# A change to a kernel

A Trainium2 kernel in Tile. Each change is traced through the code before it is run; then its result is given, and at the end why.

## The inputs

From the reference program:

~~~python
D_MODEL = 1024
BATCH = 1
SEQ = 4096
DEPTH = 2
N_HEADS = 16
N_KV_HEADS = 4
HEAD_DIM = 64
GROUP = N_HEADS // N_KV_HEADS
ATTN_WIDTH = N_HEADS * HEAD_DIM
KV_WIDTH = N_KV_HEADS * HEAD_DIM
WINDOW = 128
BLOCK = 128
ATTN_IN = 2 * ATTN_WIDTH + 2 * KV_WIDTH
POOL_WIDTH = D_MODEL
POOL_WINDOWS = (2, 4, 8, 16)
N_POOL_GROUPS = len(POOL_WINDOWS)
POOL_GC = POOL_WIDTH // N_POOL_GROUPS
POOL_IN = 2 * POOL_WIDTH
N_MIXERS = 2
N_A = (DEPTH + 1) // 2
N_B = DEPTH // 2
EPS = 1e-6
kernel_name = "hybrid_swa_sink_multiscale_pool"
_drawn_inputs = setup_inputs
def setup_inputs(seed: int = 0) -> dict:
    key = jax.random.key(seed)
    ks = jax.random.split(key, 12)
    out_scale = 1.0 / math.sqrt(2.0 * DEPTH)
    x = jax.random.normal(ks[0], (BATCH, SEQ, D_MODEL), jnp.float32)
    norm_g = 1.0 + 0.05 * jax.random.normal(ks[1], (DEPTH, D_MODEL), jnp.float32)
    attn_w_in = jax.random.normal(ks[2], (N_A, D_MODEL, ATTN_IN), jnp.float32) * D_MODEL ** -0.5
    attn_sinks = 0.5 * jax.random.normal(ks[3], (N_A, N_HEADS), jnp.float32)
    attn_w_out = jax.random.normal(ks[4], (N_A, ATTN_WIDTH, D_MODEL), jnp.float32) * ATTN_WIDTH ** -0.5 * out_scale
    pool_w_in = jax.random.normal(ks[5], (N_B, D_MODEL, POOL_IN), jnp.float32) * D_MODEL ** -0.5
    pool_w_mix = jax.random.normal(ks[6], (N_B, N_POOL_GROUPS, POOL_GC, POOL_GC), jnp.float32) * POOL_GC ** -0.5
    pool_scale = 1.0 + 0.1 * jax.random.normal(ks[7], (N_B, POOL_WIDTH), jnp.float32)
    pool_w_out = jax.random.normal(ks[8], (N_B, POOL_WIDTH, D_MODEL), jnp.float32) * POOL_WIDTH ** -0.5 * out_scale
    final_g = 1.0 + 0.05 * jax.random.normal(ks[9], (D_MODEL,), jnp.float32)
    return {"x": x, "norm_g": norm_g, "attn_w_in": attn_w_in, "attn_sinks": attn_sinks,
            "attn_w_out": attn_w_out, "pool_w_in": pool_w_in, "pool_w_mix": pool_w_mix,
            "pool_scale": pool_scale, "pool_w_out": pool_w_out, "final_g": final_g}
def setup_inputs(seed=0):
    import zlib
    import numpy as np
    out = dict(_drawn_inputs(seed))
    spreads = {}
    factors = {'norm_g': 2.839, 'attn_sinks': 31.392}
    for name, (base, spread) in spreads.items():
        noise = np.random.default_rng([zlib.crc32(name.encode()), seed]).standard_normal(out[name].shape)
        drawn = base * np.exp(spread * noise) if base else spread * noise
        out[name] = __import__('jax').numpy.asarray(drawn.astype(out[name].dtype))
    for name, factor in factors.items():
        out[name] = (out[name] * factor).astype(out[name].dtype)
    return out
~~~

## The kernel

This version passes the check below.

~~~python
from contextlib import ExitStack
import concourse.bass as bass
import concourse.tile as tile
from concourse import mybir
from concourse._compat import with_exitstack
from concourse.masks import make_identity
F32 = mybir.dt.float32
F32R = mybir.dt.float32r
I8 = mybir.dt.int8
AF = mybir.ActivationFunctionType
ALU = mybir.AluOpType
AX = mybir.AxisListType
PSUM = bass.MemoryType.PSUM
DRAM = bass.MemoryType.DRAM
S = 4096
D = 1024
NH = 16
G = 512
NG = S // G
NB = G // 128
NK = D // 128
UC = 256
NKV = 4
WINDOWS = (2, 4, 8, 16)
EPS = 1e-6
SCALE = 0.125
HUGE = -1.0e38
def f32(ap):
    return ap.bitcast(F32)
@with_exitstack
def trunk_kernel(ctx, tc, x_rows, x_q, ng, w_a_in, sinks, w_a_out, wu_t, wmix, pscale, w_b_z, w_b_out, fing, out):
    nc = tc.nc
    E = ctx.enter_context
    const = E(tc.tile_pool(name="const", bufs=1))
    dram = E(tc.tile_pool(name="dram", bufs=1, space=DRAM))
    hp = E(tc.tile_pool(name="hp", bufs=1))
    wp = E(tc.tile_pool(name="wp", bufs=1))
    sp = E(tc.tile_pool(name="sp", bufs=1))
    psum = E(tc.tile_pool(name="psum", bufs=1, space=PSUM))
    x1 = [dram.tile([4, 128, NB, UC], F32, name=f"x1_{g}") for g in range(NG)]
    wum = [dram.tile([128, NK, UC], F32, name=f"wum_{j}") for j in range(4)]
    ident = const.tile([128, 128], F32, name="ident")
    make_identity(nc, ident)
    ng_sb = const.tile([128, 2, NK], F32, name="ng_sb")
    nc.sync.dma_start(ng_sb, ng)
    nsink = const.tile([128, NH], F32, name="nsink")
    nc.sync.dma_start(nsink, sinks.partition_broadcast(128))
    sink = const.tile([128, NH], F32, name="sink")
    nc.vector.tensor_copy(sink, nsink)
    nc.vector.tensor_scalar(nsink, sink, -1.0, None, op0=ALU.mult)
    mhalf = const.tile([128, NB], F32, name="mhalf")
    nc.vector.memset(mhalf, -0.5)
    neg = const.tile([128, 1], F32, name="neg")
    nc.vector.memset(neg, HUGE)
    one8 = const.tile([128, 4, 128], I8, name="one8")
    nc.gpsimd.memset(one8, 1)
    mask = const.tile([128, 4, 128], I8, name="mask")
    nc.gpsimd.affine_select(out=mask, in_=one8, pattern=[[0, 4], [1, 128]], compare_op=ALU.is_ge,
                            fill=0.0, base=-1, channel_multiplier=-1)
    ucar = const.tile([128, 4, 2, 16], F32, name="ucar")
    nc.vector.memset(ucar, 0.0)
    cfix = const.tile([128, 4, 16], F32, name="cfix")
    nc.vector.memset(cfix, 1.0)
    for j, w in enumerate(WINDOWS):
        for t in range(w - 1):
            nc.gpsimd.memset(cfix[:, j, t:t + 1], float(w) / (t + 1))
    kt = sp.tile([128, NKV, 2, 128 + G], F32R, tag="kt", name="kt")
    vt = sp.tile([128, NB + 1, NKV, 128], F32R, tag="vt", name="vt")
    pool_tiles = {}
    nc.vector.memset(kt[:, :, :, 0:128].bitcast(F32), 0.0)
    nc.vector.memset(vt[:, 0].bitcast(F32), 0.0)
    def mm_tile(name):
        return psum.tile([128, 2, 512], F32, tag="mm", bufs=2, name=name)
    def pt_tile(name):
        return psum.tile([128, 512], F32, tag="pt", bufs=2, name=name)
    a_t = {}
    def a_tile(j, s):
        a_t[j] = sp.tile([128, 2, 2 * G], F32R, tag=f"a{j}", name=f"a{j}_{s}")
        return a_t[j]
    def split_sb(dst_hi, dst_lo, src, lo_engine=None):
        nc.scalar.copy(dst_hi, src)
        (lo_engine or nc.vector).tensor_sub(dst_lo, src, f32(dst_hi))
    events = []
    def at(t, fn, *args):
        events.append((t, len(events), fn, args))
    wtiles = {}
    wraws = {}
    def w_load(U, src, hf):
        t = wp.tile([128, 4, UC], F32, tag="wraw", bufs=3, name=f"wraw{U}_{hf}")
        nc.sync.dma_start(t, src[:, 4 * hf:4 * hf + 4, :])
        wraws[U, hf] = t
    def w_split(U, hf):
        raw = wraws.pop((U, hf))
        t = wp.tile([128, 2, 4, UC], F32R, tag="w", bufs=4, name=f"w{U}_{hf}")
        split_sb(t[:, 0], t[:, 1], raw)
        wtiles[U, hf] = t
    xns = {}
    hts = {}
    def xn_load(s):
        for b in range(NB):
            t = sp.tile([128, D], F32, tag="xn", bufs=NB, name=f"xn{s}_{b}")
            if s < NG:
                r = s * G + b * 128
                nc.sync.dma_start(t, x_rows[r:r + 128, :])
            else:
                nc.sync.dma_start(t.rearrange("p (n c) -> p n c", n=4), x1[s - NG].rearrange("n p b c -> b p n c")[b])
            xns[s, b] = t
    def rstd_of(mv, name):
        ms = const.tile([128, NB], F32, tag="ms", bufs=2, name=f"ms_{name}")
        rs = const.tile([128, NB], F32, tag="rs", bufs=2, name=f"rs_{name}")
        nc.vector.tensor_mul(ms, mv[:, :, 0], mv[:, :, 0])
        nc.vector.scalar_tensor_tensor(ms, ms, EPS, mv[:, :, 1], op0=ALU.add, op1=ALU.add)
        nc.gpsimd.tensor_tensor(rs, ms, mhalf, op=ALU.pow)
        return rs
    mvs = {}
    def xn_stats(s, b):
        if b == 0:
            mvs[s] = const.tile([128, NB, 2], F32, tag="mv", bufs=2, name=f"mv{s}")
        st = const.tile([128, 2, 6], F32, tag="st", bufs=2, name=f"st{s}_{b}")
        for i in range(2):
            nc.vector.bn_stats(st[:, i], xns[s, b][:, 512 * i:512 * i + 512])
        nc.vector.bn_aggr(mvs[s][:, b], st)
        if b == NB - 1:
            rs = rstd_of(mvs.pop(s), f"n{s}")
            for c in range(NB):
                nc.vector.tensor_scalar(xns[s, c], xns[s, c], rs[:, c:c + 1], None, op0=ALU.mult)
    def h_chunk(s, k):
        p = pt_tile(f"xT{s}_{k}")
        for b in range(NB):
            nc.tensor.transpose(p[:, 128 * b:128 * b + 128], xns[s, b][:, 128 * k:128 * k + 128], ident)
        h = hp.tile([128, 2, G], F32R, tag="h", bufs=NK, name=f"h{s}_{k}")
        g = ng_sb[:, s // NG, k:k + 1]
        nc.scalar.activation(h[:, 0], p, AF.Copy, scale=g)
        nc.vector.scalar_tensor_tensor(h[:, 1], p, g, f32(h[:, 0]), op0=ALU.mult, op1=ALU.subtract)
        hts[s, k] = h
    PASSES = ((0, 0), (0, 1), (1, 0))
    acc = {}
    def in_piece(U, s, k):
        if k == 0:
            acc[U] = mm_tile(f"mm{U}")
        ps, w, h = acc[U], wtiles[U, k // 4], hts[s, k]
        for c in range(2):
            for i, (wl, hl) in enumerate(PASSES):
                nc.tensor.matmul(ps[:, c], w[:, wl, k % 4, 128 * c:128 * c + 128], h[:, hl],
                                 start=(k == 0 and i == 0), stop=(k == NK - 1 and i == 2))
    def tok_piece(U, s, lhs, i8):
        if i8 == 0:
            acc[U] = mm_tile(f"mm{U}")
        ps = acc[U].rearrange("p a (b c) -> p (a b) c", b=2)
        b = i8 // 2
        for k in range(4 * (i8 % 2), 4 * (i8 % 2) + 4):
            for i, (wl, hl) in enumerate(PASSES):
                nc.tensor.matmul(ps[:, b], lhs(k, hl, b), wtiles[U, k // 4][:, wl, k % 4],
                                 start=(k == 0 and i == 0), stop=(k == NK - 1 and i == 2))
    def h_lhs(s):
        return lambda k, hl, b: hts[s, k][:, hl, 128 * b:128 * b + 128]
    def a_lhs(k, hl, b):
        o = (k % 2) * G + 128 * b
        return a_t[k // 2][:, hl, o:o + 128]
    qs = {}
    def ev_k(U, s):
        ps = acc.pop(U)
        if s > 0:
            for hl in range(2):
                nc.gpsimd.tensor_scalar(kt[:, :, hl, 0:128], f32(kt[:, :, hl, G:G + 128]), 1.0, 1.0, op0=ALU.mult, op1=ALU.mult)
        for j in range(NKV):
            r = 64 * (j % 2)
            src = ps[r:r + 64, j // 2]
            for d in (r, 64 - r):
                nc.scalar.copy(kt[d:d + 64, j, 0, 128:], src)
            for d in (r, 64 - r):
                nc.vector.tensor_sub(kt[d:d + 64, j, 1, 128:], src, f32(kt[r:r + 64, j, 0, 128:]))
    def ev_q(U, s, j):
        ps = acc.pop(U)
        q = sp.tile([128, 4, G], F32R, tag="q", bufs=2, name=f"q{s}_{j}")
        for h in range(4):
            r = 64 * (h % 2)
            src = ps[r:r + 64, h // 2]
            nc.scalar.copy(q[r:r + 64, h], src)
            nc.vector.tensor_sub(q[64 - r:128 - r, h], src, f32(q[r:r + 64, h]))
        qs[s, j] = q
    def ev_v(U, s):
        ps = acc.pop(U)
        if s > 0:
            nc.gpsimd.tensor_scalar(vt[:, 0], f32(vt[:, NB]), 1.0, 1.0, op0=ALU.mult, op1=ALU.mult)
        for c in range(NB):
            src = ps.rearrange("p a (b j d) -> p (a b) j d", b=2, j=NKV)[:, c]
            nc.scalar.copy(vt[:, 1 + c, :, 0:64], src)
            nc.vector.tensor_sub(vt[:, 1 + c, :, 64:128], src, f32(vt[:, 1 + c, :, 0:64]))
    szs = {}
    def ev_z(U, s, j):
        ps = acc.pop(U)
        sz = sp.tile([128, 2, G], F32, tag="sz", bufs=1, name=f"sz{s}_{j}")
        for c in range(2):
            th = sp.tile([128, G], F32, tag="th", bufs=2, name=f"th{s}_{j}_{c}")
            nc.scalar.activation(th, ps[:, c], AF.Tanh, scale=0.5)
            nc.vector.scalar_tensor_tensor(sz[:, c], th, 1.0, ps[:, c], op0=ALU.add, op1=ALU.mult)
        szs[s, j] = sz
    def gate(s, j, o):
        sz = szs.pop((s, j)).rearrange("p c t -> p (c t)")
        nc.vector.scalar_tensor_tensor(sz, o.rearrange("p c t -> p (c t)"), 0.5, sz, op0=ALU.mult, op1=ALU.mult)
        a = a_tile(j, s)
        split_sb(a[:, 0], a[:, 1], sz)
    its = {}
    obufs = {}
    def it_scores(s, j, b):
        ps = psum.tile([128, 4, 256], F32, tag="s", bufs=1, name=f"s{s}_{j}_{b}")
        for h in range(4):
            for hl in range(2):
                nc.tensor.matmul(ps[:, h], qs[s, j][:, h, 128 * b:128 * b + 128], kt[:, j, hl, 128 * b:128 * b + 256],
                                 start=(hl == 0), stop=(hl == 1))
        sc = ps[:, :, 128:256]
        if s == 0 and b == 0:
            nc.vector.copy_predicated(sc, mask, neg.unsqueeze(2).to_broadcast([128, 4, 128]))
        else:
            nc.vector.copy_predicated(sc, mask, ps[:, :, 0:128])
        mx = const.tile([128, 4], F32, tag="mx", bufs=2, name=f"mx{s}_{j}_{b}")
        nm = const.tile([128, 4], F32, tag="nm", bufs=2, name=f"nm{s}_{j}_{b}")
        es = const.tile([128, 4], F32, tag="es", bufs=2, name=f"es{s}_{j}_{b}")
        sm = const.tile([128, 4], F32, tag="sm", bufs=2, name=f"sm{s}_{j}_{b}")
        nc.vector.tensor_reduce(mx, sc, axis=AX.X, op=ALU.max)
        nc.vector.scalar_tensor_tensor(nm, mx, -SCALE, nsink[:, 4 * j:4 * j + 4], op0=ALU.mult, op1=ALU.min)
        P = sp.tile([128, 4, 128], F32, tag="P", bufs=2, name=f"P{s}_{j}_{b}")
        for h in range(4):
            nc.scalar.activation(P[:, h], sc[:, h], AF.Exp, bias=nm[:, h:h + 1], scale=SCALE, accum_out=sm[:, h:h + 1])
        nc.vector.tensor_add(es, nm, sink[:, 4 * j:4 * j + 4])
        nc.scalar.activation(es, es, AF.Exp)
        nc.vector.tensor_add(sm, sm, es)
        nc.vector.reciprocal(sm, sm)
        nc.gpsimd.tensor_mul(P, P, sm.unsqueeze(2).to_broadcast([128, 4, 128]))
        its[s, j, b] = P
    def it_turn(s, j, b):
        P = its.pop((s, j, b))
        p = pt_tile(f"pT{s}_{j}_{b}")
        for h in range(4):
            nc.tensor.transpose(p[:, 128 * h:128 * h + 128], P[:, h], ident)
        tp = sp.tile([128, 2, 4, 128], F32R, tag="tp", bufs=1, name=f"tp{s}_{j}_{b}")
        tq = sp.tile([128, 2, 4, 128], F32R, tag="tq", bufs=1, name=f"tq{s}_{j}_{b}")
        pv = p.rearrange("p (h q) -> p h q", h=4)
        nc.scalar.copy(tp[:, 0], pv)
        nc.vector.tensor_sub(tp[:, 1], pv, f32(tp[:, 0]))
        tpf, tqf = (t.rearrange("p l h q -> p (l h) q") for t in (tp, tq))
        nc.gpsimd.affine_select(out=tqf, in_=f32(tpf), pattern=[[0, 8], [1, 128]], compare_op=ALU.is_ge,
                                fill=0.0, base=0, channel_multiplier=-1)
        if not (s == 0 and b == 0):
            nc.gpsimd.affine_select(out=tpf, in_=f32(tpf), pattern=[[0, 8], [-1, 128]], compare_op=ALU.is_ge,
                                    fill=0.0, base=-1, channel_multiplier=1)
        its[s, j, b] = (tp, tq)
    def it_pv(s, j, b):
        tp, tq = its.pop((s, j, b))
        if b == 0:
            obufs[s, j] = sp.tile([128, 2, G], F32, tag="o", bufs=3, name=f"o{s}_{j}")
        o = obufs[s, j]
        po = pt_tile(f"po{s}_{j}_{b}")
        parts = [(tq, b + 1)] if s == 0 and b == 0 else [(tp, b), (tq, b + 1)]
        n = 2 * len(parts)
        i = 0
        for t, slot in parts:
            for hl in range(2):
                nc.tensor.matmul(po, vt[:, slot, j], t[:, hl].rearrange("p h q -> p (h q)"), start=(i == 0), stop=(i == n - 1))
                i += 1
        pv = po.rearrange("p (c r q) -> p c r q", c=2, r=2)
        tmp = sp.tile([128, 2, 128], F32, tag="tmp", bufs=2, name=f"tmp{s}_{j}_{b}")
        for r in range(2):
            d, e = 64 * r, 64 - 64 * r
            nc.scalar.copy(tmp[d:d + 64], pv[e:e + 64, :, r])
            nc.vector.tensor_add(o[d:d + 64, :, 128 * b:128 * b + 128], pv[d:d + 64, :, r], tmp[d:d + 64])
    def gate_a(s, j):
        gate(s, j, obufs.pop((s, j)))
    us = {}
    def ev_u(U, s, j):
        ps = acc.pop(U)
        first = s == NG
        u = sp.tile([128, 2, G + 16], F32, tag="q", bufs=2, name=f"u{s}_{j}")
        nc.scalar.copy(u[:, :, 0:16], ucar[:, j])
        nc.scalar.copy(u[:, :, 16:], ps)
        nc.scalar.copy(ucar[:, j], u[:, :, G:G + 16])
        if "sums" not in pool_tiles:
            pool_tiles["sums"] = sp.tile([128, 2, 2, G + 16], F32, tag="vt", name="sums")
        tmps = [pool_tiles["sums"][:, i] for i in range(2)]
        w = WINDOWS[j]
        src, step, lo, i = u, 1, 0, 0
        while step < w:
            dst = tmps[i]
            lo += step
            nc.vector.tensor_add(dst[:, :, lo:], src[:, :, lo:], src[:, :, lo - step:G + 16 - step])
            src, step, i = dst, 2 * step, 1 - i
        if first:
            nc.vector.tensor_mul(src[:, :, 16:32], src[:, :, 16:32], cfix[:, j].unsqueeze(1).to_broadcast([128, 2, 16]))
        p = sp.tile([128, 2, G], F32, tag="o", bufs=3, name=f"p{s}_{j}")
        nc.vector.scalar_tensor_tensor(p, src[:, :, 16:], 1.0 / w, u[:, :, 16:], op0=ALU.mult, op1=ALU.subtract)
        us[s, j] = p
    def gate_b(s, j):
        gate(s, j, us.pop((s, j)))
    ress = {}
    rslot = [0]
    def res_load(s, n):
        if s < NG:
            t = sp.tile([128, NB, UC], F32, tag="res", bufs=2, name=f"res{s}_{n}")
            nc.sync.dma_start(t, x_q[s, n])
        else:
            i = rslot[0] % 5
            rslot[0] += 1
            if "res" not in pool_tiles:
                pool_tiles["res"] = sp.tile([128, 5, NB, UC], F32, tag="kt", name="resb")
            t = pool_tiles["res"][:, i]
            nc.sync.dma_start(t, x1[s - NG][n])
        ress[s, n] = t
    fst = {}
    def ev_o(U, s, n):
        ps = acc.pop(U).rearrange("p a (b c) -> p (a b) c", b=2)
        t = ress[s, n]
        nc.vector.tensor_add(t, t, ps)
        if s < NG:
            nc.sync.dma_start(x1[s][n], t)
            del ress[s, n]
            return
        if n == 0:
            fst[s] = const.tile([128, NB, 4, 6], F32, tag="fst", bufs=2, name=f"fst{s}")
        for b in range(NB):
            nc.vector.bn_stats(fst[s][:, b, n], t[:, b])
        if n < 3:
            return
        mv = const.tile([128, NB, 2], F32, tag="mv", bufs=2, name=f"fmv{s}")
        for b in range(NB):
            nc.vector.bn_aggr(mv[:, b], fst[s][:, b])
        rs = rstd_of(mv, f"f{s}")
        for m in range(4):
            t = ress.pop((s, m))
            for b in range(NB):
                nc.vector.scalar_tensor_tensor(t[:, b], t[:, b], rs[:, b:b + 1], fgb[:, UC * m:UC * m + UC], op0=ALU.mult, op1=ALU.mult)
            nc.sync.dma_start(out[s - NG, m], t)
    fgb = const.tile([128, D], F32, name="fgb")
    def prep():
        nc.sync.dma_start(fgb, pscale.partition_broadcast(128))
        for g2 in range(2):
            raw = wp.tile([128, 4, UC], F32, tag="wraw", bufs=3, name=f"mixraw{g2}")
            nc.sync.dma_start(raw, wmix[:, 4 * g2:4 * g2 + 4])
            wm = wp.tile([128, 2, 4, UC], F32R, tag="w", bufs=4, name=f"mix{g2}")
            split_sb(wm[:, 0], wm[:, 1], raw)
            for gg in range(2):
                g = 2 * g2 + gg
                ut = []
                for c in range(2):
                    raw = wp.tile([128, 4, UC], F32, tag="wraw", bufs=3, name=f"uraw{g}_{c}")
                    raw = raw.rearrange("p a b -> p (a b)")
                    nc.sync.dma_start(raw, wu_t[g, c])
                    t = a_tile(2 * gg + c, f"prep{g}")
                    split_sb(t[:, 0], t[:, 1], raw)
                    ut.append(t)
                for hf in range(2):
                    ps = mm_tile(f"prep{g}_{hf}").rearrange("p a (b c) -> p (a b) c", b=2)
                    for kk in range(4):
                        k = 4 * hf + kk
                        i = 0
                        for c in range(2):
                            for ul, ml in PASSES:
                                nc.tensor.matmul(ps[:, kk], ut[c][:, ul, 128 * k:128 * k + 128], wm[:, ml, 2 * gg + c],
                                                 start=(i == 0), stop=(i == 5))
                                i += 1
                    st = sp.tile([128, NB, UC], F32, tag="res", bufs=2, name=f"wst{g}_{hf}")
                    nc.vector.tensor_mul(st, ps, fgb[:, UC * g:UC * g + UC].unsqueeze(1).to_broadcast([128, 4, UC]))
                    nc.sync.dma_start(wum[g][:, 4 * hf:4 * hf + 4, :], st)
    U = 0
    def unit(kind, s, j, t):
        nonlocal U
        u = U
        U += 1
        if kind == "out":
            src = (w_a_out if s < NG else w_b_out)[j]
        elif s < NG:
            src = w_a_in[{"q": j, "k": 4, "v": 5, "z": 6 + j}[kind]]
        else:
            src = wum[j] if kind == "u" else w_b_z[j]
        at(t - 2.0, w_load, u, src, 0)
        at(t - 1.5, w_load, u, src, 1)
        at(t - 0.9, w_split, u, 0)
        at(t - 0.4, w_split, u, 1)
        if kind == "out":
            at(t - 1.6, res_load, s, j)
        for i in range(8):
            if kind == "out":
                at(t + i / 8, tok_piece, u, s, a_lhs, i)
            elif kind == "v":
                at(t + i / 8, tok_piece, u, s, h_lhs(s), i)
            else:
                at(t + i / 8, in_piece, u, s, i)
        end = t + 0.999
        if kind == "k":
            at(end, ev_k, u, s)
        elif kind == "v":
            at(end, ev_v, u, s)
        elif kind == "out":
            at(end, ev_o, u, s, j)
        else:
            at(end, {"q": ev_q, "z": ev_z, "u": ev_u}[kind], u, s, j)
    base = 0.0
    at(-9, xn_load, 0)
    for b in range(NB):
        at(-8, xn_stats, 0, b)
    for k in range(NK):
        at(-7, h_chunk, 0, k)
    at(-6, prep)
    for s in range(2 * NG + 1):
        outs = [("out", n) for n in range(4)] if s > 0 else [None] * 4
        if s < NG:
            order = [("k", 0), ("q", 0), ("v", 0), outs[0], ("q", 1), outs[1], outs[2], ("q", 2), outs[3],
                     ("z", 0), ("q", 3), ("z", 1), ("z", 2), ("z", 3)]
        elif s < 2 * NG:
            order = [("u", 0)] + outs + [("z", 0), ("u", 1), ("z", 1), ("u", 2), ("z", 2), ("u", 3), ("z", 3)]
        else:
            order = outs
        order = [o for o in order if o]
        for i, (kind, j) in enumerate(order):
            unit(kind, s - 1 if kind == "out" else s, j, base + i)
        L = len(order)
        if s < NG:
            sc = ([2.2, 2.9, 3.6, 4.3, 5.2, 5.9, 6.6, 7.3, 8.2, 8.9, 9.6, 10.3, 11.2, 11.9, 12.6, 13.3] if s else
                  [2.2, 2.8, 3.4, 4.0, 4.6, 5.1, 5.7, 6.2, 6.8, 7.3, 7.9, 8.4, 8.9, 9.4, 9.9, 10.4])
            for i in range(16):
                j, b, t = i // 4, i % 4, base + sc[i]
                at(t, it_scores, s, j, b)
                at(t + 0.75, it_turn, s, j, b)
                at(t + 1.5, it_pv, s, j, b)
            for j in range(4):
                t = max(base + order.index(("z", j)) + 1.0, base + sc[4 * j + 3] + 1.5)
                at(t, gate_a, s, j)
        elif s < 2 * NG:
            for j in range(4):
                at(base + order.index(("z", j)) + 1.0, gate_b, s, j)
        if s + 1 < 2 * NG:
            at(base + 1.5, xn_load, s + 1)
            for b in range(NB):
                at(base + 3.0 + b, xn_stats, s + 1, b)
            for k in range(NK):
                at(base + L - 1 + (k + 1) / 8 + 0.01, h_chunk, s + 1, k)
        if s == 1:
            at(base, lambda: nc.sync.dma_start(fgb, fing.partition_broadcast(128)))
        base += L
    for t, _, fn, args in sorted(events, key=lambda e: e[:2]):
        fn(*args)
_INS = ["x_rows", "x_q", "ng", "w_a_in", "sinks", "w_a_out", "wu_t", "wmix", "pscale", "w_b_z", "w_b_out", "fing"]
def _layout(np, i):
    def units(w):
        return w.reshape(NK, 128, -1, UC).transpose(2, 1, 0, 3)
    x = i["x"][0]
    w_b = i["pool_w_in"][0]
    return {
        "x_rows": x,
        "x_q": x.reshape(NG, NB, 128, 4, UC).transpose(0, 3, 2, 1, 4),
        "ng": i["norm_g"].reshape(2, NK, 128).transpose(2, 0, 1),
        "w_a_in": units(i["attn_w_in"][0]),
        "sinks": i["attn_sinks"][0],
        "w_a_out": units(i["attn_w_out"][0]),
        "wu_t": w_b[:, :D].T.reshape(4, 2, 128, D),
        "wmix": i["pool_w_mix"][0].reshape(8, 128, UC).transpose(1, 0, 2),
        "pscale": i["pool_scale"][0],
        "w_b_z": units(w_b[:, D:]),
        "w_b_out": units(i["pool_w_out"][0]),
        "fing": i["final_g"],
    }
def kernel(**inputs):
    import numpy as np
    import concourse.bacc as bacc
    from concourse.bass_utils import run_bass_kernel_spmd
    laid = _layout(np, {k: np.asarray(v) for k, v in inputs.items()})
    nc = bacc.Bacc("TRN2", target_bir_lowering=False, num_devices=1, dynamic_dma_scratch_size=1024)
    arrays, args = {}, []
    for name in _INS:
        a = np.ascontiguousarray(laid[name])
        arrays[f"in_{name}"] = a
        args.append(nc.dram_tensor(f"in_{name}", a.shape, mybir.dt.from_np(a.dtype), kind="ExternalInput").ap())
    shape = (NG, 4, 128, NB, UC)
    args.append(nc.dram_tensor("out_0", shape, F32, kind="ExternalOutput").ap())
    with tile.TileContext(nc) as tc:
        trunk_kernel(tc, *args)
    r = run_bass_kernel_spmd(nc, [arrays], core_ids=[0])
    y = r.results[0]["out_0"].reshape(shape)
    return np.ascontiguousarray(y.transpose(0, 3, 2, 1, 4).reshape(1, S, D))
~~~

## The check

Each version is built for the chip and then run in the instruction-level simulator with its race detector on. The run must end, and the outputs must be finite and agree with the reference within bounds. A version can fail by a data race, a semaphore race, a deadlock, NaN or inf, wrong values, a read of memory that it has not written, or a refusal by the build. The simulator fills memory that was never written with NaN and refuses most reads of bytes that still belong to an earlier tile. Tile gives a tile its slot at its first write; tiles of one tag take their slots in the order in which the code first writes them, while other ready work may be reordered; a deadlock over slots is found when the kernel is built.

## Change 1, to the kernel above

~~~diff
--- before.py
+++ after.py
@@ -28,7 +28,7 @@
 def f32(ap):
     return ap.bitcast(F32)
 @with_exitstack
-def trunk_kernel(ctx, tc, x_rows, x_q, ng, w_a_in, sinks, w_a_out, wu_t, wmix, pscale, w_b_z, w_b_out, fing, out):
+def trunk_kernel(ctx, tc, xt, ng, w_a_in, sinks, w_a_out, wu_t, wmix, pscale, w_b_z, w_b_out, fg, out):
     nc = tc.nc
     E = ctx.enter_context
     const = E(tc.tile_pool(name="const", bufs=1))
@@ -37,7 +37,8 @@
     wp = E(tc.tile_pool(name="wp", bufs=1))
     sp = E(tc.tile_pool(name="sp", bufs=1))
     psum = E(tc.tile_pool(name="psum", bufs=1, space=PSUM))
-    x1 = [dram.tile([4, 128, NB, UC], F32, name=f"x1_{g}") for g in range(NG)]
+    x1 = [dram.tile([4, 128, 2, G], F32, name=f"x1_{g}") for g in range(NG)]
+    rsd = [dram.tile([NB, 128], F32, name=f"rsd_{g}") for g in range(3 * NG)]
     wum = [dram.tile([128, NK, UC], F32, name=f"wum_{j}") for j in range(4)]
     ident = const.tile([128, 128], F32, name="ident")
     make_identity(nc, ident)
@@ -50,6 +51,10 @@
     nc.vector.tensor_scalar(nsink, sink, -1.0, None, op0=ALU.mult)
     mhalf = const.tile([128, NB], F32, name="mhalf")
     nc.vector.memset(mhalf, -0.5)
+    ones = const.tile([128, 1], F32, name="ones")
+    nc.vector.memset(ones, 1.0)
+    fg_sb = const.tile([128, NK], F32, name="fg_sb")
+    nc.sync.dma_start(fg_sb, fg)
     neg = const.tile([128, 1], F32, name="neg")
     nc.vector.memset(neg, HUGE)
     one8 = const.tile([128, 4, 128], I8, name="one8")
@@ -91,72 +96,83 @@
         wraws[U, hf] = t
     def w_split(U, hf):
         raw = wraws.pop((U, hf))
-        t = wp.tile([128, 2, 4, UC], F32R, tag="w", bufs=4, name=f"w{U}_{hf}")
+        t = wp.tile([128, 2, 4, UC], F32R, tag="w", bufs=3, name=f"w{U}_{hf}")
         split_sb(t[:, 0], t[:, 1], raw)
         wtiles[U, hf] = t
-    xns = {}
+    xts = {}
+    bcs = {}
+    sums = {}
     hts = {}
-    def xn_load(s):
+    def xt_load(s):
+        for n in range(4):
+            t = sp.tile([128, 2, G], F32, tag="xt", bufs=4, name=f"xt{s}_{n}")
+            nc.sync.dma_start(t, xt[s, n] if s < NG else x1[s - NG][n])
+            xts[s, n] = t
+    def square(key, n, t, engine):
+        if n == 0:
+            sums[key] = sp.tile([128, 2, G], F32, tag="sq", bufs=1, name=f"sq{key}")
+            nc.scalar.activation(sums[key], t, AF.Square)
+            return
+        q = sp.tile([128, 2, G], F32, tag="sr", bufs=1, name=f"sr{key}_{n}")
+        nc.scalar.activation(q, t, AF.Square)
+        engine.tensor_add(sums[key], sums[key], q)
+        if n == 3:
+            engine.tensor_add(sums[key][:, 0], sums[key][:, 0], sums[key][:, 1])
+    def rstd(key, near=False):
+        sq = sums.pop(key)
+        p = pt_tile(f"ms{key}")
         for b in range(NB):
-            t = sp.tile([128, D], F32, tag="xn", bufs=NB, name=f"xn{s}_{b}")
-            if s < NG:
-                r = s * G + b * 128
-                nc.sync.dma_start(t, x_rows[r:r + 128, :])
-            else:
-                nc.sync.dma_start(t.rearrange("p (n c) -> p n c", n=4), x1[s - NG].rearrange("n p b c -> b p n c")[b])
-            xns[s, b] = t
-    def rstd_of(mv, name):
-        ms = const.tile([128, NB], F32, tag="ms", bufs=2, name=f"ms_{name}")
-        rs = const.tile([128, NB], F32, tag="rs", bufs=2, name=f"rs_{name}")
-        nc.vector.tensor_mul(ms, mv[:, :, 0], mv[:, :, 0])
-        nc.vector.scalar_tensor_tensor(ms, ms, EPS, mv[:, :, 1], op0=ALU.add, op1=ALU.add)
+            nc.tensor.matmul(p[:, b:b + 1], sq[:, 0, 128 * b:128 * b + 128], ones, start=True, stop=True)
+        ms = const.tile([128, NB], F32, tag="ms", bufs=2, name=f"ms_{key}")
+        rs = const.tile([128, NB], F32, tag="rs", bufs=2, name=f"rs_{key}")
+        nc.vector.tensor_scalar(ms, p[:, 0:NB], 1.0 / D, EPS, op0=ALU.mult, op1=ALU.add)
         nc.gpsimd.tensor_tensor(rs, ms, mhalf, op=ALU.pow)
-        return rs
-    mvs = {}
-    def xn_stats(s, b):
-        if b == 0:
-            mvs[s] = const.tile([128, NB, 2], F32, tag="mv", bufs=2, name=f"mv{s}")
-        st = const.tile([128, 2, 6], F32, tag="st", bufs=2, name=f"st{s}_{b}")
-        for i in range(2):
-            nc.vector.bn_stats(st[:, i], xns[s, b][:, 512 * i:512 * i + 512])
-        nc.vector.bn_aggr(mvs[s][:, b], st)
-        if b == NB - 1:
-            rs = rstd_of(mvs.pop(s), f"n{s}")
-            for c in range(NB):
-                nc.vector.tensor_scalar(xns[s, c], xns[s, c], rs[:, c:c + 1], None, op0=ALU.mult)
+        if near:
+            p = pt_tile(f"bc{key}")
+            for b in range(NB):
+                nc.tensor.matmul(p[:, 128 * b:128 * b + 128], rs[:, b:b + 1].to_broadcast([128, 128]), ident, start=True, stop=True)
+            bcs[key] = p
+            return
+        p = pt_tile(f"rT{key}")
+        nc.tensor.transpose(p[0:NB, 0:128], rs, ident)
+        rt = const.tile([NB, 128], F32, tag="rt", bufs=2, name=f"rt_{key}")
+        nc.vector.tensor_copy(rt, p[0:NB, 0:128])
+        nc.sync.dma_start(rsd[key], rt)
+        bc = sp.tile([128, G], F32, tag="bc", bufs=1, name=f"bc{key}")
+        nc.sync.dma_start(bc, rsd[key].rearrange("b p -> (b p)").partition_broadcast(128))
+        bcs[key] = bc
+    def x_square(s, n):
+        square(s, n, xts[s, n], nc.vector if s == 0 else nc.gpsimd)
+    def x_scale(s, k):
+        t = xts[s, k // 2][:, k % 2]
+        nc.vector.scalar_tensor_tensor(t, t, ng_sb[:, s // NG, k:k + 1], bcs[s], op0=ALU.mult, op1=ALU.mult)
     def h_chunk(s, k):
-        p = pt_tile(f"xT{s}_{k}")
-        for b in range(NB):
-            nc.tensor.transpose(p[:, 128 * b:128 * b + 128], xns[s, b][:, 128 * k:128 * k + 128], ident)
         h = hp.tile([128, 2, G], F32R, tag="h", bufs=NK, name=f"h{s}_{k}")
-        g = ng_sb[:, s // NG, k:k + 1]
-        nc.scalar.activation(h[:, 0], p, AF.Copy, scale=g)
-        nc.vector.scalar_tensor_tensor(h[:, 1], p, g, f32(h[:, 0]), op0=ALU.mult, op1=ALU.subtract)
+        split_sb(h[:, 0], h[:, 1], xts[s, k // 2][:, k % 2])
         hts[s, k] = h
     PASSES = ((0, 0), (0, 1), (1, 0))
     acc = {}
-    def in_piece(U, s, k):
+    def in_piece(U, k, rhs):
         if k == 0:
             acc[U] = mm_tile(f"mm{U}")
-        ps, w, h = acc[U], wtiles[U, k // 4], hts[s, k]
+        ps, w = acc[U], wtiles[U, k // 4]
         for c in range(2):
             for i, (wl, hl) in enumerate(PASSES):
-                nc.tensor.matmul(ps[:, c], w[:, wl, k % 4, 128 * c:128 * c + 128], h[:, hl],
+                nc.tensor.matmul(ps[:, c], w[:, wl, k % 4, 128 * c:128 * c + 128], rhs(k, hl),
                                  start=(k == 0 and i == 0), stop=(k == NK - 1 and i == 2))
-    def tok_piece(U, s, lhs, i8):
+    def v_piece(U, s, i8):
         if i8 == 0:
             acc[U] = mm_tile(f"mm{U}")
         ps = acc[U].rearrange("p a (b c) -> p (a b) c", b=2)
         b = i8 // 2
         for k in range(4 * (i8 % 2), 4 * (i8 % 2) + 4):
             for i, (wl, hl) in enumerate(PASSES):
-                nc.tensor.matmul(ps[:, b], lhs(k, hl, b), wtiles[U, k // 4][:, wl, k % 4],
+                nc.tensor.matmul(ps[:, b], hts[s, k][:, hl, 128 * b:128 * b + 128], wtiles[U, k // 4][:, wl, k % 4],
                                  start=(k == 0 and i == 0), stop=(k == NK - 1 and i == 2))
-    def h_lhs(s):
-        return lambda k, hl, b: hts[s, k][:, hl, 128 * b:128 * b + 128]
-    def a_lhs(k, hl, b):
-        o = (k % 2) * G + 128 * b
-        return a_t[k // 2][:, hl, o:o + 128]
+    def h_rhs(s):
+        return lambda k, hl: hts[s, k][:, hl]
+    def a_rhs(k, hl):
+        return a_t[k // 2][:, hl, (k % 2) * G:(k % 2) * G + G]
     qs = {}
     def ev_k(U, s):
         ps = acc.pop(U)
@@ -296,47 +312,41 @@
     rslot = [0]
     def res_load(s, n):
         if s < NG:
-            t = sp.tile([128, NB, UC], F32, tag="res", bufs=2, name=f"res{s}_{n}")
-            nc.sync.dma_start(t, x_q[s, n])
+            t = sp.tile([128, 2, G], F32, tag="res", bufs=2, name=f"res{s}_{n}")
+            nc.sync.dma_start(t, xt[s, n])
         else:
             i = rslot[0] % 5
             rslot[0] += 1
             if "res" not in pool_tiles:
-                pool_tiles["res"] = sp.tile([128, 5, NB, UC], F32, tag="kt", name="resb")
+                pool_tiles["res"] = sp.tile([128, 5, 2, G], F32, tag="kt", name="resb")
             t = pool_tiles["res"][:, i]
             nc.sync.dma_start(t, x1[s - NG][n])
         ress[s, n] = t
-    fst = {}
     def ev_o(U, s, n):
-        ps = acc.pop(U).rearrange("p a (b c) -> p (a b) c", b=2)
+        ps = acc.pop(U)
         t = ress[s, n]
         nc.vector.tensor_add(t, t, ps)
         if s < NG:
             nc.sync.dma_start(x1[s][n], t)
             del ress[s, n]
             return
-        if n == 0:
-            fst[s] = const.tile([128, NB, 4, 6], F32, tag="fst", bufs=2, name=f"fst{s}")
-        for b in range(NB):
-            nc.vector.bn_stats(fst[s][:, b, n], t[:, b])
-        if n < 3:
-            return
-        mv = const.tile([128, NB, 2], F32, tag="mv", bufs=2, name=f"fmv{s}")
-        for b in range(NB):
-            nc.vector.bn_aggr(mv[:, b], fst[s][:, b])
-        rs = rstd_of(mv, f"f{s}")
-        for m in range(4):
-            t = ress.pop((s, m))
-            for b in range(NB):
-                nc.vector.scalar_tensor_tensor(t[:, b], t[:, b], rs[:, b:b + 1], fgb[:, UC * m:UC * m + UC], op0=ALU.mult, op1=ALU.mult)
-            nc.sync.dma_start(out[s - NG, m], t)
-    fgb = const.tile([128, D], F32, name="fgb")
+        last = s == 2 * NG - 1
+        square(NG + s, n, t, nc.vector if last else nc.gpsimd)
+        if n == 3:
+            rstd(NG + s, near=last)
+            bc = bcs.pop(NG + s)
+            for k in range(NK):
+                t = ress[s, k // 2][:, k % 2]
+                nc.vector.scalar_tensor_tensor(t, t, fg_sb[:, k:k + 1], bc, op0=ALU.mult, op1=ALU.mult)
+                if k % 2:
+                    nc.sync.dma_start(out[s - NG, k // 2], ress.pop((s, k // 2)))
     def prep():
+        fgb = sp.tile([128, D], F32, tag="o", bufs=3, name="pscale")
         nc.sync.dma_start(fgb, pscale.partition_broadcast(128))
         for g2 in range(2):
             raw = wp.tile([128, 4, UC], F32, tag="wraw", bufs=3, name=f"mixraw{g2}")
             nc.sync.dma_start(raw, wmix[:, 4 * g2:4 * g2 + 4])
-            wm = wp.tile([128, 2, 4, UC], F32R, tag="w", bufs=4, name=f"mix{g2}")
+            wm = wp.tile([128, 2, 4, UC], F32R, tag="w", bufs=3, name=f"mix{g2}")
             split_sb(wm[:, 0], wm[:, 1], raw)
             for gg in range(2):
                 g = 2 * g2 + gg
@@ -358,7 +368,7 @@
                                 nc.tensor.matmul(ps[:, kk], ut[c][:, ul, 128 * k:128 * k + 128], wm[:, ml, 2 * gg + c],
                                                  start=(i == 0), stop=(i == 5))
                                 i += 1
-                    st = sp.tile([128, NB, UC], F32, tag="res", bufs=2, name=f"wst{g}_{hf}")
+                    st = sp.tile([128, 4, UC], F32, tag="res", bufs=2, name=f"wst{g}_{hf}")
                     nc.vector.tensor_mul(st, ps, fgb[:, UC * g:UC * g + UC].unsqueeze(1).to_broadcast([128, 4, UC]))
                     nc.sync.dma_start(wum[g][:, 4 * hf:4 * hf + 4, :], st)
     U = 0
@@ -380,11 +390,11 @@
             at(t - 1.6, res_load, s, j)
         for i in range(8):
             if kind == "out":
-                at(t + i / 8, tok_piece, u, s, a_lhs, i)
+                at(t + i / 8, in_piece, u, i, a_rhs)
             elif kind == "v":
-                at(t + i / 8, tok_piece, u, s, h_lhs(s), i)
+                at(t + i / 8, v_piece, u, s, i)
             else:
-                at(t + i / 8, in_piece, u, s, i)
+                at(t + i / 8, in_piece, u, i, h_rhs(s))
         end = t + 0.999
         if kind == "k":
             at(end, ev_k, u, s)
@@ -395,10 +405,12 @@
         else:
             at(end, {"q": ev_q, "z": ev_z, "u": ev_u}[kind], u, s, j)
     base = 0.0
-    at(-9, xn_load, 0)
-    for b in range(NB):
-        at(-8, xn_stats, 0, b)
+    at(-9, xt_load, 0)
+    for n in range(4):
+        at(-8, x_square, 0, n)
+    at(-7, rstd, 0)
     for k in range(NK):
+        at(-7, x_scale, 0, k)
         at(-7, h_chunk, 0, k)
     at(-6, prep)
     for s in range(2 * NG + 1):
@@ -429,25 +441,24 @@
             for j in range(4):
                 at(base + order.index(("z", j)) + 1.0, gate_b, s, j)
         if s + 1 < 2 * NG:
-            at(base + 1.5, xn_load, s + 1)
-            for b in range(NB):
-                at(base + 3.0 + b, xn_stats, s + 1, b)
+            at(base + 1.5, xt_load, s + 1)
+            for n in range(4):
+                at(base + (3.0 + n if s < NG else 5.3 + 0.7 * n), x_square, s + 1, n)
+            at(base + (7.2 if s < NG else 8.3), rstd, s + 1)
             for k in range(NK):
+                at(base + L - 2.5 + k / 8, x_scale, s + 1, k)
                 at(base + L - 1 + (k + 1) / 8 + 0.01, h_chunk, s + 1, k)
-        if s == 1:
-            at(base, lambda: nc.sync.dma_start(fgb, fing.partition_broadcast(128)))
         base += L
     for t, _, fn, args in sorted(events, key=lambda e: e[:2]):
         fn(*args)
-_INS = ["x_rows", "x_q", "ng", "w_a_in", "sinks", "w_a_out", "wu_t", "wmix", "pscale", "w_b_z", "w_b_out", "fing"]
+_INS = ["xt", "ng", "w_a_in", "sinks", "w_a_out", "wu_t", "wmix", "pscale", "w_b_z", "w_b_out", "fg"]
 def _layout(np, i):
     def units(w):
         return w.reshape(NK, 128, -1, UC).transpose(2, 1, 0, 3)
     x = i["x"][0]
     w_b = i["pool_w_in"][0]
     return {
-        "x_rows": x,
-        "x_q": x.reshape(NG, NB, 128, 4, UC).transpose(0, 3, 2, 1, 4),
+        "xt": x.T.reshape(4, 2, 128, NG, G).transpose(3, 0, 2, 1, 4),
         "ng": i["norm_g"].reshape(2, NK, 128).transpose(2, 0, 1),
         "w_a_in": units(i["attn_w_in"][0]),
         "sinks": i["attn_sinks"][0],
@@ -457,7 +468,7 @@
         "pscale": i["pool_scale"][0],
         "w_b_z": units(w_b[:, D:]),
         "w_b_out": units(i["pool_w_out"][0]),
-        "fing": i["final_g"],
+        "fg": i["final_g"].reshape(NK, 128).T,
     }
 def kernel(**inputs):
     import numpy as np
@@ -470,10 +481,10 @@
         a = np.ascontiguousarray(laid[name])
         arrays[f"in_{name}"] = a
         args.append(nc.dram_tensor(f"in_{name}", a.shape, mybir.dt.from_np(a.dtype), kind="ExternalInput").ap())
-    shape = (NG, 4, 128, NB, UC)
+    shape = (NG, 4, 128, 2, G)
     args.append(nc.dram_tensor("out_0", shape, F32, kind="ExternalOutput").ap())
     with tile.TileContext(nc) as tc:
         trunk_kernel(tc, *args)
     r = run_bass_kernel_spmd(nc, [arrays], core_ids=[0])
     y = r.results[0]["out_0"].reshape(shape)
-    return np.ascontiguousarray(y.transpose(0, 3, 2, 1, 4).reshape(1, S, D))
+    return np.ascontiguousarray(y.transpose(0, 4, 1, 3, 2).reshape(1, S, D))
~~~

### Trace

1. Hunks in order.
- Signature: `xt` and `fg` replace `x_rows`, `x_q`, `fing`.
- DRAM: `x1` becomes `[4, 128, 2, G]`; 24 tiles `rsd` `[4, 128]` are new.
- Constants: `ones`, `fg_sb` are new.
- Tag `w`: 4 buffers become 3. Tag `xn` gives way to `xt` (4); `sq`, `sr`, `bc` (1 each) and `rt` (2) are new; `mv`, `st`, `fst` and the constant `fgb` go.
- Statistics: squares on ScalarE, column sums on TensorE, the result broadcast through DRAM or, for the last group, through PSUM tag `pt`.
- `h_chunk` no longer transposes. The output projection uses `in_piece` with `a_rhs`.
- `res`, `resb`, `ev_o` become channel-major. `prep` takes `fgb` from tag `o`.
- Events, `_layout` and the final host transpose change.

2. Layout. `x.T.reshape(4, 2, 128, NG, G).transpose(3, 0, 2, 1, 4)` gives [g, n, p, c, t], channel 256n+128c+p. `x_scale` takes k as `xts[s, k // 2][:, k % 2]`, channel 128k+p, matching `ng_sb[:, s // NG, k:k + 1]`. `fg` is `reshape(NK, 128).T`, so column k holds the same channels. The host's `transpose(0, 4, 1, 3, 2)` yields g, t, n, c, p, which flattens to (token, channel). All agree.

3. Output projection. Stationary `w[:, wl, k % 4, 128 * c:128 * c + 128]` contracts with `a_t[k // 2][:, hl, (k % 2) * G:...]`, [128, 512]. The result is output channel 256j+128c+p by token in `ps[:, c]`, one 2 KiB bank per c. `gate` flattens (c, t), so chunk k%2 is the right slice. `tensor_add(t, t, ps)` pairs [128, 2, 512] on both sides, with one PSUM input. Within a bank, start falls on k=0, i=0 and stop on k=7, i=2.

4. Statistics arithmetic. After n=3, `sums[key][:, 0]` holds eight squared channels per partition. `matmul(p[:, b:b + 1], sq[:, 0, 128b...], ones)` sums over 128 partitions: 1024 channels, token 128b+p at row p. The four start=True matmuls share a bank. The Trainium skill's PSUM page says such a start clears bits, not data; each column is a single matmul, so earlier columns remain. `1.0 / D, EPS` and the power -0.5 then give the reciprocal root mean square.

5. Broadcast. `transpose(p[0:NB, 0:128], rs, ident)` writes [4, 128]; only that part is copied to `rt`, so nothing unwritten is read. Flattening "b p" gives 128b+p, the token order of `xt`. The DRAM write and read pass through a DRAM tile, whose dependence Tile tracks as it does for `x1`. Keys run 0 to 15 for norms and NG+8=16 to NG+15=23 at the end; `rsd` has 3·8=24. Last group: sum over k of rs[k,b]·ident[k,n] is rs[n,b] on every row, so the PSUM `bc` is right. The multiplies then have one PSUM tensor input; their pointer scalar is in SBUF.

6. Can `sq`/`sr`, one buffer each, interleave two keys and lock? Stage s=9: outputs have indices 1 to 4, so final squares fall at base+1.999, 2.999, 3.999, 4.999, with `rstd(16)` at 4.999. `x_square(10, n)` falls at 5.3, 6.0, 6.7, 7.4, with `rstd(10)` at 8.3. Attention stages have no final squares: 3, 4, 5, 6, then 7.2. At s=8 the outputs belong to s=7 and return early. Stages 15 and 16 have no next norm after 15. Every key closes before the next opens. `bc`: written at 4.999 and consumed there, again at 8.3 and consumed from 9.5 to 10.375 (L=12). No overlap.

7. Shortest stage with a next norm, s=0, L=10: `rstd` at 7.2, `x_scale` from 7.5 to 8.375, `h_chunk` from 9.135. `x_scale` follows all squares and precedes every split. At -7 the insertion order is `rstd`, then scale and chunk for each k. `xt_load(s + 1)` at base+1.5 follows the last old `h_chunk` at base+0.01, and four buffers suffice. `h` for k is rewritten at L-1+(k+1)/8+0.01, after piece k at L-1+k/8.

8. Three `w` buffers. An `in_piece` unit at t reads half 0 until t+0.375 and half 1 until t+0.875; the next splits are at t+0.1 and t+0.6, so three slots fit. The v unit reads both halves alternately: half 0 last at t+0.75. The next unit's second split, at t+0.6, therefore finds v's two halves and its own first half occupying all slots, before v's last half-0 reader in code order. Does that close a cycle? Remaining v pieces need `acc[U]`, already allocated, the `h` tiles and both v halves, already split. None needs the blocked split, and other ready work may go ahead. So PE finishes piece i8=6, the slot frees and the split goes on: a stall only. `prep` holds two `w` tiles at most at a time plus the earlier one draining.

9. Does `pt` lock with the new tiles? `ms`, `rT`, and for the last group `bc`, are written and consumed within one event, as are `pT` and `po`. The order is serially executable with two banks. Total banks remain mm 4 + pt 2 + s 2 = 8.

10. Names and other tags. `prep`'s `fgb` is 4096 B, like the `o` tiles; its DMA writes it before the multiplies. `resb` is 5·1024·4=20480 B, equal to `kt`. Five-slot rotation is as before: four loads pending until `ress.pop`, with the next stage's loads later in code. `x1[7]` is written in stage 8 and loaded in stage 14. `gate_b(15, 3)` and stage 16's first piece share a time, but the gate was registered first.

11. Space: +4096+4096+2048 for `sq`, `sr`, `bc`, +1024 `rt`, +36 constants; `xt` equals `xn`; -8192 for `w`, -4096 for `fgb`, -768 `fst` and small tiles. The net is a decrease.

12. Engine legality. GpSimd adds touch only SBUF; Square on ScalarE reads SBUF. The broadcast stationary operand keeps dim 0 over partitions and steps 0 in the free dimension, in fp32; the Trainium skill does not say that a zero step is barred, and the access pattern expresses it with element steps alone. This form is the least settled operand.

13. Forecast: no wrong index, cycle or unwritten read follows from the lines. The riskiest new access is the v-unit overlap on three `w` buffers, closed by v's pieces needing only tiles already written; second is the zero-step stationary. A pass is expected.

Verdict before the run: it passes the check (chance of passing: 82 in 100).

### Result

The version passed the check.

## Why change 1 passed

A near version deadlocked:

~~~text
DeadlockException: Deadlock detected!
Tile xt11_0_16710 (needed by I-16711, InstDMACopy from kernel.py::109) is waiting for a slot of tag 'xt' of pool 'sp' (bufs=4); all of that tag's slots are held by xt10_0_15808, xt10_1_15810, xt10_2_15812, xt10_3_15814.
Tile sq10_15913 (needed by I-15914, InstActivation from kernel.py::114) is waiting for a slot of tag 'sq' of pool 'sp' (bufs=1); all of that tag's slots are held by sq16_15838.
Tile sr16_3_16032 (needed by I-16033, InstActivation from kernel.py::117) is waiting for a slot of tag 'sr' of pool 'sp' (bufs=1); all of that tag's slots are held by sr10_1_15978.
[cut]
~~~

From that version to this one:

~~~diff
--- before.py
+++ after.py
@@ -444,6 +444,6 @@
             at(base + 1.5, xt_load, s + 1)
             for n in range(4):
-                at(base + 3.0 + n, x_square, s + 1, n)
-            at(base + 7.2, rstd, s + 1)
+                at(base + (3.0 + n if s < NG else 5.3 + 0.7 * n), x_square, s + 1, n)
+            at(base + (7.2 if s < NG else 8.3), rstd, s + 1)
             for k in range(NK):
                 at(base + L - 2.5 + k / 8, x_scale, s + 1, k)
~~~

`sq` and `sr` have one buffer each, and in each of stages 9 to 14 two norms use them: the final norm of the previous group and the input norm of the next.

In stage 9 the final squares of key 16 fall at base+1.999, 2.999, 3.999 and 4.999, and the last of these runs `rstd(NG + s, near=last)`, which reads `sq16`. The near version put the squares of key 10 at base+3.0, 4.0, 5.0 and 6.0. Code order was then `sq16`, `sq10` (3.0), `sr10_1` (4.0), `sr16_3` (4.999). `sr10_1` held the only `sr` slot; its add needs `sq10`; `sq10` waits for `sq16`; `sq16` is freed only after `sr16_3` is added and `rstd` has run; `sr16_3` waits for `sr10_1`. The message names these holders. The `xt11` wait likely follows from it, since `xt10` waits for `rstd(10)`.

`at(base + (3.0 + n if s < NG else 5.3 + 0.7 * n), x_square, s + 1, n)` moves key 10 to 5.3, 6.0, 6.7 and 7.4, after key 16 closes at 4.999, and `rstd` moves to 8.3. The deciding rule, that tiles of one tag are first written in code order, is stated with the check; the message shows its effect.

The trace in hindsight. Step 6 decided it: it recounted 1.999 to 4.999 against 5.3 to 7.4 and found that each key closes before the next opens. It did not spell out the cycle that the earlier times would close. Step 13 is false in its ranking: "The riskiest new access is the v-unit overlap on three `w` buffers". The narrow margin is `sq`/`sr`: 5.3 against 4.999, a gap of 0.301 before the first square of key 10, and the near version deadlocked there. Step 8 also overcounts `prep`: it splits only two `w` tiles in all, `mix0` and `mix1`, so there is no earlier one beside those two. The pass settles the build's and simulator's acceptance of the zero-step stationary in step 12, and that the stall feared in step 8 is no deadlock. Step 12 rested on the Trainium skill's silence; what the chip does with that operand is not run.

To carry over. When two reductions share single-buffer accumulator and scratch tags, list the first writes of each tag in code order across both. Confirm that one reduction's last read comes before the other's first write.
